# A change to a kernel

A Trainium2 kernel in raw Bass. Each change is traced through the code before it is run; then its result is given, and at the end why.

## The inputs

From the reference program:

~~~python
D_MODEL = 1024
BATCH = 1
SEQ = 512
DEPTH = 2
GRID_W = 64
D_MIX = D_MODEL
ATTN_WIDTH = D_MIX // 2
SSD_WIDTH = D_MIX - ATTN_WIDTH
HEAD_DIM = 64
N_Q_HEADS = ATTN_WIDTH // HEAD_DIM
N_KV_HEADS = 2
KV_WIDTH = N_KV_HEADS * HEAD_DIM
Q_BLOCK = 128
ROPE_THETA = 10000.0
ROPE_AXIS_DIM = HEAD_DIM // 2
SSD_HEAD_DIM = 64
SSD_HEADS = SSD_WIDTH // SSD_HEAD_DIM
SSD_GROUPS = 2
D_STATE = 128
D_CONV = 5
CONV_PAD = D_CONV // 2
CHUNK = 128
CONV_CH = SSD_WIDTH + 2 * SSD_GROUPS * D_STATE
DT_MIN = 0.001
DT_MAX = 0.1
D_IN_PROJ = ATTN_WIDTH + 2 * KV_WIDTH + SSD_WIDTH + CONV_CH + 2 * SSD_HEADS
D_FF = -(-8 * D_MODEL // (3 * 256)) * 256
EPS = 1e-6
DEPTH_2 = 1
HG_HEADS = 8
HG_HEAD_DIM = 128
HG_WIDTH = HG_HEADS * HG_HEAD_DIM
HG_CHUNK = 64
LRU_WIDTH = D_MODEL
LRU_HEADS = 8
LRU_HEAD_DIM = LRU_WIDTH // LRU_HEADS
LRU_CONV = 4
LRU_C = 8.0
CONV_WIDTH = D_MODEL
CONV_KERNEL = 31
N_BRANCH = 3
D_FF_2 = 2816
_first_inputs = second_inputs
_narrow_inputs = second_inputs
def setup_inputs(seed=0):
    out = dict(first_inputs(seed))
    for name, value in second_inputs(seed + 1).items():
        if name != "x":
            out[name + "_2"] = value
    return out
def setup_inputs(seed=0):
    import zlib
    import numpy as np
    out = dict(_drawn_inputs(seed))
    spreads = {}
    factors = {'q_norm_w': 8.0,
     'k_norm_w': 8.0,
     'cv_dw_b_2': 3.15,
     'cv_ln_g_2': 5.155,
     'cv_ln_b_2': 5.108}
    for name, (base, spread) in spreads.items():
        noise = np.random.default_rng([zlib.crc32(name.encode()), seed]).standard_normal(out[name].shape)
        drawn = base * np.exp(spread * noise) if base else spread * noise
        out[name] = __import__('jax').numpy.asarray(drawn.astype(out[name].dtype))
    for name, factor in factors.items():
        out[name] = (out[name] * factor).astype(out[name].dtype)
    return out
~~~

## The kernel

This version passes the check below. Parts that the changes do not touch are left out, as marked.

~~~python
import numpy as np
import concourse.bass as bass
from concourse import mybir
F32 = mybir.dt.float32
F32R = mybir.dt.float32r
U8 = mybir.dt.uint8
ALU = mybir.AluOpType
ACT = mybir.ActivationFunctionType
AX = mybir.AxisListType.X
P = 128
T = 512
D = 1024
DT = 8
FT = 22
NH = 8
CH = 4
RAW = 4
# ... lines 18 to 23 stand in the diff
MIX_PART = {"hf": 1024, "hq": 0, "hg": 3072, "ca": 6144, "cb": 7168}
MIX_ORDER = [(what, j + i) for j in range(0, 6, 2) for group in (("hf",), ("hq",), ("hg",), ("ca", "cb")) for i in range(2) for what in group]
MIX_ORDER += [(what, j) for group in (("hf", "hq", "hg"), ("ca", "cb")) for j in (6, 7) for what in group]
IN_ORDER = (4, 0, 10, 11, 12, 13, 14, 15, 1, 2, 3, 16, 17)
TINY = 2.0 ** -63
NORM_FFN = (1, 3, 5, 7)
ADD_FFN = (1, 3, 4, 6)
ADD_SCALE = (1.0, 1.0, 1.0, 1.0, 0.5, 1.0, 0.5)
AFTER_FFN = {2: 0, 5: 1, 6: 2, 8: 3}
AFTER_NORM = {1: 2, 3: 5, 5: 6, 7: 8}
# ... lines 34 to 42 stand in the diff
def plan():
    s = []
    def fm(name, i, c0, rows=((0, DT),)):
        for r0, nr in rows:
            s.append((name, i, r0, nr, c0, P))
    def tm(name, i, c0):
        for r0 in range(0, DT, 2):
            s.append((name, i, r0, 2, c0, 512))
    down = ((0, 8), (8, 8), (16, 6))
# ... lines 52 to 110 left out
SIGNALS = (
    "act_bsig act_bt act_ca act_cbsig act_chain act_conv0 act_cv0 act_cvout act_cvsilu act_dexp act_half act_spread "
    "act_ex act_exp act_fk act_ga act_gact act_gelu act_gln act_gm act_gsilu act_gsq act_high act_lx "
    "act_mu act_prs act_own act_pt act_qsilu act_raw act_root5 act_rooted act_silu act_sof act_square act_tanh act_v act_xb0 "
    "act_xhigh act_uhi act_xsilu act_xta act_yv act_yz act_zsilu dve_acc dve_add dve_cen dve_chain dve_conv dve_cscale "
    "dve_cu dve_da dve_dt dve_gd dve_gi dve_goff dve_gs dve_gt dve_gyb dve_hv dve_low dve_low0 act_high0 dve_mask "
# ... lines 117 to 123 stand in the diff
    "rmm": (("pe", 0.86),), "swap": (("sp", 1.8),), "kdup": (("sp", 3.0),), "xT": (("pe", 0.45),), "bT": (("pe", 0.45),), "dtT": (("pe", 0.45),),
    "vT": (("pe", 0.45),), "zT": (("pe", 0.45),), "cums": (("pe", 0.6),), "st": (("pe", 0.87),), "sc": (("pe", 0.45),),
    "run": (("pe", 0.9),), "runa": (("dve", 0.75),), "runb": (("dve", 0.75),), "dec": (("pe", 1.0),), "off": (("pe", 0.87),), "yt": (("pe", 1.75),), "ytc": (("act", 0.6),), "yb": (("pe", 0.45),), "qk": (("pe", 1.2),), "pT": (("pe", 0.45),),
    "pv": (("pe", 0.95),), "lp": (("pe", 0.65),), "near": (("pe", 0.45),), "far": (("pe", 0.9),), "ro": (("pe", 2.1),), "romm": (("pe", 0.86),),
    "gates": (("pe", 1.72),), "mean": (("pe", 0.86),), "cmm": (("pe", 0.86),), "macc": (("dve", 0.7),), "cacc": (("dve", 0.7),),
    "high": (("act", 1.04),), "uhi": (("act", 0.71),), "hhi": (("act", 0.62),), "sq": (("act", 0.61),), "root": (("act", 1.4),),
    "silu": (("act", 0.6),), "fhi": (("act", 0.62),), "zsilu": (("act", 0.65),), "conv0": (("act", 0.69),),
    "xsilu": (("act", 0.69),), "raw": (("act", 0.61),), "v": (("act", 1.0),), "rsq": (("act", 0.6),),
    "rroot": (("act", 1.35),), "xta": (("act", 0.75),), "bt": (("act", 0.61),), "ex": (("act", 0.7),),
# ... lines 133 to 139 left out
    "low": (("dve", 1.23),), "ulo": (("dve", 0.75),), "scale": (("dve", 0.75),), "hlo": (("dve", 0.7),), "acc": (("dve", 0.7),),
    "gs": (("dve", 0.7),), "mul": (("dve", 0.7),), "flo": (("dve", 0.7),), "add": (("dve", 1.5),), "xscale": (("dve", 0.75),),
    "conv": (("dve", 3.2),), "dt": (("dve", 0.5),), "rcs": (("dve", 1.5),), "rope": (("dve", 1.4),), "xtd": (("dve", 0.7),),
    "dta": (("dve", 0.3), ("act", 0.5), ("dve", 0.2), ("act", 0.3), ("dve", 1.0)), "dte": (("dve", 0.4),),
    "xd": (("dve", 0.7),), "stadd": (("dve", 1.0),), "mask": (("dve", 0.7),), "xc": (("dve", 1.4),),
    "w": (("dve", 0.7),), "ya": (("pool", 1.1),), "goff": (("dve", 1.5),), "gyb": (("dve", 1.5),), "zout": (("dve", 0.7),),
    "yz": (("act", 0.65), ("dve", 0.75)), "max": (("dve", 0.7),), "nrm": (("dve", 0.2),), "prs": (("act", 0.66),),
    "yv": (("act", 0.35), ("dve", 0.35)), "hv": (("dve", 0.75),),
    "cu": (("dve", 0.7),), "rf": (("dve", 1.1),), "tots": (("dve", 1.8),), "up": (("dve", 0.75),),
# ... lines 149 to 160 stand in the diff
}
AHEAD = 1.0
PR_OF = [i % 3 if i < 8 else (3, 4, 2, 0, 1)[(i - 8) % 5] for i in range(4 * NH)]
PR_BEFORE = {i: max(k for k in range(i) if PR_OF[k] == PR_OF[i]) for i in range(4 * NH) if PR_OF[i] in PR_OF[:i]}
TOKEN_BLOCKS = (((0, 0), (1, 0), (2, 0), (3, 0)), ((0, 1), (0, 2), (0, 3), (1, 1)),
                ((1, 2), (1, 3), (2, 1), (3, 1)), ((2, 2), (3, 2), (2, 3), (3, 3)))
class Order:
# ... lines 168 to 173 left out
        self.bank, self.after = {}, {}
        self.emptied, self.bank_end, self.held = {b: [] for b in range(8)}, [0.0] * 8, set()
# ... lines 176 to 178 left out
        self.slot_of, self.final, self.low, self.rhs, self.token = {}, {}, {}, {}, {}
        self.x = {}
        self.x_now = [("xload", j) for j in range(DT)]
        self.chains, self.filler, self.pace = [], [], 0.1
    def add(self, *step):
        group = GROUP.get(step[0], step[0])
        self.count[group] = self.n[step] = self.count.get(group, 0) + 1
        self.steps.append(step)
        t = self.now
        if FUNCTIONS.get(step[0], self.functions) != self.functions:
            self.functions = FUNCTIONS[step[0]]
            self.engine_end["act"] += 1.28
        for engine, us in TIMES.get(step[0], ()):
            t = self.engine_end[engine] = max(t, self.engine_end[engine]) + us
            if engine == "pe":
                self.now = t
            t += HANDOVER
        self.end[step] = t
        return step
    def take(self, key, ring="main"):
        self.run(lambda: any(b not in self.held for b in self.ring[ring]))
        b = min((b for b in self.ring[ring] if b not in self.held), key=lambda b: self.bank_end[b])
        self.held.add(b)
        self.bank[key], self.after[key] = b, self.emptied[b]
    def free(self, key, *evictions):
        b = self.bank[key]
        self.held.discard(b)
        self.emptied[b] = list(evictions)
        self.bank_end[b] = max(self.end[step] for _, step in evictions)
# ... lines 208 to 216 left out
    def split(self, k, high):
        yield from self.until(high)
        self.low[k] = self.add("low", k)
        self.load()
    def slot(self, name, i, r0, c0):
        k = self.next_slot
        self.next_slot += 1
        s = self.slots[k]
        assert s[:3] + (s[4],) == (name, i, r0, c0), (s, name, i, r0, c0)
        self.advance()
        self.run(lambda: k in self.low)
        return k
    def release(self):
        self.used += 1
        self.advance()
    def spawn(self, chain):
        self.chains.append([self.now, chain])
# ... lines 234 to 239 left out
    def beat(self):
        while any(c[0] <= self.now for c in self.chains):
            self.resume(min(self.chains, key=lambda c: c[0]))
            self.fill(self.now)
        self.fill(self.now)
# ... lines 245 to 268 left out
    def added(self, *steps):
        while any(s not in self.n for s in steps):
            yield 0.1
    def room(self, count=1, ring="side"):
        while sum(b not in self.held and self.bank_end[b] <= self.now for b in self.ring[ring]) < count:
            yield 0.1
# ... lines 275 to 277 left out
        for r0, nr in rows:
# ... lines 279 to 285 left out
        self.final[p] = k
# ... lines 287 to 306 left out
        for r0 in range(0, DT, 2):
# ... lines 308 to 316 left out
        self.final[p] = k
# ... lines 318 to 327 left out
    def new_x(self, m, j):
# ... lines 329 to 332 left out
        self.x["sq", m, j] = x
        self.add("sq", m, j)
        if m != 8:
            self.add("ulo", m, j)
        if j > 0 and (m, j) != (8, DT - 1):
# ... lines 338 to 345 stand in the diff
        count = 2 if m in (*TOKEN_NORM, 5) else 1
        if m == 5:
            yield 1.6
        yield from self.room(count)
        for t in range(count):
            self.take(("sum", m, t), "side")
        yield self.add("sum", m)
        done = self.add("root", m)
# ... lines 354 to 363 left out
        self.x_now[j] = self.add("add", a, j)
# ... lines 365 to 368 left out
    def ffn(self, f, gate, up, down, i, up0):
# ... lines 370 to 374 left out
        for j in range(FT):
# ... lines 376 to 381 left out
            self.free(("up", f, j), ("dve_mul", self.add("mul", f, j)))
            self.add("fhi", f, j)
            self.add("flo", f, j)
            if m == 5 and 4 <= j < 4 + DT:
# ... lines 386 to 393 stand in the diff
            yield from self.until(("rmm", l, t - 1))
        yield self.add("rsq", l, t)
        yield from self.room()
        self.take(("rmm", l, t), "side")
        yield self.add("rmm", l, t)
        if t > 0:
            yield from self.until(("rope", l, t - 1))
        root = self.add("rroot", l, t)
# ... lines 402 to 415 left out
    def head_chunk(self, l, i):
# ... lines 417 to 423 left out
        exp = self.add("exp", l, i)
# ... lines 425 to 466 left out
    def conv(self, l, j):
# ... lines 468 to 472 left out
        done = self.add("conv", l, j)
# ... lines 474 to 512 left out
    def ssd_states(self, l):
# ... lines 514 to 518 left out
        ex = self.add("ex", l)
# ... lines 520 to 522 left out
        for d in range(2):
            done = self.add("xd", l, 0, d)
        yield done
        for n in range(3):
            yield from self.room(2)
            for d in range(2):
                self.take(("st", l, n, d), "side")
                done = self.add("st", l, n, d)
# ... lines 531 to 534 left out
            for d in range(2):
                done = self.add("stadd", l, n, d)
# ... lines 537 to 539 left out
    def ssd_decay(self, l):
# ... lines 541 to 551 left out
        for c in range(CH):
# ... lines 553 to 558 left out
            for i in range(4):
                dexp = self.add("dexp", l, c, i)
# ... lines 561 to 641 left out
        self.ring.update(main=(4, 5, 6), side=(0, 1, 2, 3, 7))
# ... lines 643 to 656 left out
        self.ring.update(main=tuple(range(8)), side=tuple(range(8)))
# ... lines 658 to 667 left out
        self.ring.update(main=(0, 1, 2, 3), side=(4, 5, 6, 7))
# ... lines 669 to 693 left out
    def crossed(self, j):
# ... lines 695 to 719 left out
        root = self.add("roroot", j)
# ... lines 721 to 812 left out
    def center(self):
# ... lines 814 to 832 left out
        root = self.add("croot")
# ... lines 834 to 881 left out
        self.ring.update(main=(0, 1, 2, 3, 4, 5), side=(6, 7))
# ... lines 883 to 887 left out
        self.ring.update(main=(0, 1, 2, 3), side=(4, 5, 6, 7))
# ... lines 889 to 943 left out
    def whole(self):
# ... lines 945 to 955 left out
        for j in range(0, DT, 2):
# ... lines 957 to 967 left out
            for kind, i in (("sq", j - 2), ("sq", j - 1), ("acc", j - 2), ("acc", j - 1)):
                if i > 0 or i == 0 and kind == "sq":
                    self.add(kind, 0, i)
        for kind, i in (("sq", DT - 2), ("sq", DT - 1), ("acc", DT - 2), ("acc", DT - 1)):
            self.add(kind, 0, i)
        self.next_split = SPL
        for _ in range(RAW):
            self.load()
        for l in range(2):
# ... lines 977 to 988 stand in the diff
    o = Order().whole()
    n = o.n
    at, nvec = columns()
# ... lines 992 to 999 left out
    X = sb("X", 0, [DT, T])
    WR = sb("WR", 16, [RAW, SLOT])
    WHI = sb("WHI", 32, [SPL, SLOT], F32R)
    WLO = sb("WLO", 48, [SPL, SLOT], F32R)
    CON = sb("CON", 64, [7, P])
# ... lines 1005 to 1015 left out
    ACC = sb("ACC", 204, [T])
    SQF, SQ, HF = two_by_two("SQF", 74)
    RS = sb("RS", 82, [T])
    HHI = sb("HHI", 84, [DT, T], F32R)
    HLO = sb("HLO", 100, [DT, T], F32R)
    YHI = sb("YHI", 116, [DT, T], F32R)
    YLO = sb("YLO", 132, [DT, T], F32R)
    FHI = sb("FHI", 116, [FT, T], F32R)
    FLO = sb("FLO", 160, [FT, T], F32R)
# ... lines 1025 to 1029 left out
    XBC = sb("XBC", 164, [DT, T])
# ... lines 1031 to 1069 left out
    MLO = sb("MLO", 148, [DT, T], F32R)
    MHI = sb("MHI", 164, [DT, T], F32R)
    CVA = sb("CVA", 148, [2, T])
# ... lines 1073 to 1092 left out
    PS = [nc.alloc_psum_tensor(f"PS{i}", [P, 512], F32) for i in range(8)]
    IDN, ONES, BONES, TRIF, TRIB, UP, LOW = (CON[:, i, :] for i in range(7))
    def vec(name, i=0, n=1):
        return VEC[:, at[name] + i:at[name] + i + n]
    S = {name: nc.alloc_semaphore(name) for name in SIGNALS}
    s_head, s_con, s_rope, s_hb, s_out, s_spill, s_lim, s_part, s_keys = (nc.alloc_semaphore(x) for x in ("s_head", "s_con", "s_rope", "s_hb", "s_out", "s_spill", "s_lim", "s_part", "s_keys"))
# ... lines 1099 to 1106 left out
    for _, _, _, nr, _, ncol in o.slots:
        offset.append(offset[-1] + P * nr * ncol)
    def norm_weight(m, j):
        if m == 5:
            return W45[:, j:j + 1]
        return VEC[:, NORM_COLUMN[m] + j:NORM_COLUMN[m] + j + 1]
    def rooted(q, m):
        if m == 5:
            q.wait_ge(S["dve_root5"], 2)
        else:
            q.wait_ge(S["act_rooted"], n["root", m])
    def col(l, name, i=0, count=1):
        return VEC[:, at[name, l] + i:at[name, l] + i + count]
    def slot_tiles(k):
        part = slice(0 if k else 512, o.slots[k][3] * o.slots[k][5])
        return WR[:, k % RAW, part], WHI[:, k % SPL, part], WLO[:, k % SPL, part]
    def weights(k):
        size = o.slots[k][3] * o.slots[k][5]
        hi, lo = WHI[:, k % SPL, 0:size], WLO[:, k % SPL, 0:size]
        return (x.rearrange("p (r c) -> p r c", r=o.slots[k][3]) for x in (hi, lo))
# ... lines 1127 to 1143 left out
        def wait_ge(self, sem, value):
            if self.passed.get(id(sem), 0) < value:
                self.passed[id(sem)] = value
                self.engine.wait_ge(sem, value)
    def weights_split(q, k):
        q.wait_ge(S["dve_low"], n[o.low[k]])
    def emptied(q, key):
        for signal, step in o.after[key]:
            q.wait_ge(S[signal], n[step])
    def done(q, p):
        q.wait_ge(S["pe_slot"], o.final[p] + 1)
    def done_chunk(q, p, c):
        if c == CH - 1:
            q.wait_ge(S["pe_slot"], o.final[p] + 1)
        else:
            q.wait_ge(S["pe_token"], (CH - 1) * (DT // 2 * o.token[p] + DT // 2 - 1) + c + 1)
    def x_ready(q, made):
        kind, i, *j = made if made[0] != "xload" else (made[0], 0, made[1])
        if kind == "xload":
            q.wait_ge(s_x[j[0]], 16)
        elif kind == "back":
            q.wait_ge(s_back[j[0]], 16 * (i + 1))
        elif kind == "add":
            q.wait_ge(S["dve_add"], n[made])
        else:
            q.wait_ge(S["dve_xscale"], n[made])
    def tensor_engine(e):
# ... lines 1171 to 1177 left out
        q.wait_ge(S["dve_warm"], 1)
        for _ in range(3):
            e.matmul(PS[7][:, :], WARM[:, 0:P], WARM[:, :], start=True, stop=True)
        for step in o.steps:
            kind, *a = step
            if kind == "row":
                p, r = a
                k, i, nr = o.slot_of[p, r]
                out = PS[o.bank[p]][:, :]
                hi, lo = weights(k)
                first, final = r == 0, k == o.final[p] and i == nr - 1
# ... lines 1189 to 1193 left out
                if right == "H":
                    xhi, xlo = HHI[:, r, :], HLO[:, r, :]
                    q.wait_ge(S["dve_xlow"], n["hlo", of[0], r])
# ... lines 1197 to 1199 left out
                elif right == "split" and of[0] == 3:
                    xhi, xlo = MHI[:, r, :], MLO[:, r, :]
                    q.wait_ge(S["dve_xlow"], n["yls", 3, r])
                elif right == "F":
                    xhi, xlo = FHI[:, r, :], FLO[:, r, :]
                    q.wait_ge(S["dve_xlow"], n["flo", of[0], r])
                else:
# ... lines 1207 to 1211 left out
                    elif right == "heads":
                        q.wait_ge(S["dve_xlow"], n["ylo", r])
                    else:
                        q.wait_ge(S["dve_xlow"], n["yls", of[0], r])
# ... lines 1216 to 1218 left out
                if i == nr - 1:
                    t.then_inc(S["pe_slot"], 1)
                elif p[0] == "raw" and p[2] == 1 and r % 2:
                    t.then_inc(S["pe_urow"], 1)
            elif kind == "trow":
                p, r0, c = a
                k = o.slot_of[p, r0]
                hi, lo = weights(k)
# ... lines 1227 to 1229 left out
                for i in range(2):
# ... lines 1231 to 1233 left out
                    elif c == 0:
                        weights_split(q, k)
                    q.wait_ge(S["dve_ulo"], n["ulo", o.rhs[p][1], r])
                    xhi, xlo = HHI[:, r, c * P:(c + 1) * P], HLO[:, r, c * P:(c + 1) * P]
                    e.matmul(out, xhi, hi[:, i, :], start=r == 0, stop=False)
                    e.matmul(out, xhi, lo[:, i, :], start=False, stop=False)
                    t = e.matmul(out, xlo, hi[:, i, :], start=False, stop=r == DT - 1)
                t.then_inc(S["pe_slot" if c == CH - 1 else "pe_token"], 1)
# ... lines 1242 to 1253 stand in the diff
                q.wait_ge(S["dve_acc"], n["acc", m, DT - 1])
                emptied(q, ("sum", m, 0))
                if m in TOKEN_NORM:
                    emptied(q, ("sum", m, 1))
                    for c in range(CH):
                        e.matmul(PS[o.bank["sum", m, 1]][:, c:c + 1], ACC[:, c * P:(c + 1) * P], ONES[:, 0:1], start=True, stop=True)
                elif m == 5:
                    emptied(q, ("sum", m, 1))
                    e.matmul(PS[o.bank["sum", m, 1]][:, :], ONES, HF[:, 1, :], start=True, stop=True)
                e.matmul(PS[o.bank["sum", m, 0]][:, :], ONES, ACC[:, :], start=True, stop=True).then_inc(S["pe_ones"], 1)
            elif kind == "rmm":
                l, t = a
                emptied(q, step)
                q.wait_ge(S["act_square"], n["rsq", l, t])
                e.matmul(PS[o.bank[step]][:, :], BONES, SGB[:, 0, :], start=True, stop=True).then_inc(S["pe_ones"], 1)
            elif kind == "dtT" or kind == "vT":
                l, t = a[0], 0 if kind == "dtT" else 1
                q.wait_ge(S["act_raw"], n["raw", l, t])
                transposes(step, [RQ[:, t, c * P:(c + 1) * P] for c in range(CH)]).then_inc(S["pe_turn"], 1)
            elif kind == "xT":
                l, b = a
                q.wait_ge(S["act_xsilu"], n["xsilu", l, 3])
                transposes(step, [XBC[:, i, c * P:(c + 1) * P] for i, c in TOKEN_BLOCKS[b]]).then_inc(S["pe_turn"], 1)
            elif kind == "bT":
                l, h = a
                q.wait_ge(S["act_xsilu"], n["xsilu", l, 5])
                transposes(step, [XBC[:, 4 + i, (2 * h + c) * P:(2 * h + c + 1) * P] for c in range(2) for i in range(2)]
                           ).then_inc(S["pe_turn"], 1)
            elif kind == "cums":
                l, = a
                emptied(q, step)
                q.wait_ge(S["dve_da"], n["dta", l])
# ... lines 1286 to 1289 left out
            elif kind == "st":
# ... lines 1291 to 1298 left out
                t.then_inc(S["pe_st"], 1)
            elif kind == "sc":
# ... lines 1301 to 1306 left out
                t.then_inc(S["pe_sc"], 1)
            elif kind == "run":
                l, d, g = a
                emptied(q, step)
                q.wait_ge(S["dve_da"], n["dta", l])
# ... lines 1312 to 1337 left out
            elif kind == "yt":
# ... lines 1339 to 1348 left out
                t.then_inc(S["pe_yt"], 1)
# ... lines 1350 to 1417 left out
            elif kind == "ro":
# ... lines 1419 to 1425 left out
                kw = {"skip_group_check": True}
# ... lines 1427 to 1432 left out
                e.matmul(out[:, 3 * P:T], v[3], SAC[:, j % 2, 3, :], start=False, stop=True, **kw).then_inc(S["pe_ro"], 1)
            elif kind == "romm":
                emptied(q, step)
                q.wait_ge(S["act_square"], n["rosq", a[0]])
                e.matmul(PS[o.bank[step]][:, :], ONES, SQ[:, 0, :], start=True, stop=True).then_inc(S["pe_ones"], 1)
# ... lines 1438 to 1445 left out
            elif kind == "mean":
                emptied(q, step)
                q.wait_ge(S["dve_macc"], n["macc", 7])
                e.matmul(PS[o.bank[step]][:, :], ONES, LMU[:, :], start=True, stop=True).then_inc(S["pe_ones"], 1)
            elif kind == "cmm":
                emptied(q, step)
                q.wait_ge(S["dve_cacc"], n["cacc", 7])
                e.matmul(PS[o.bank[step]][:, :], ONES, HF[:, 1, :], start=True, stop=True).then_inc(S["pe_ones"], 1)
    def scalar_engine(e):
        q = Waits(e)
        own = [0]
        def settle(instruction):
            own[0] += 1
            instruction.then_inc(S["act_own"], 1)
            q.wait_ge(S["act_own"], own[0])
        def inverse_root(dst, src, count, eps, signal):
            settle(e.activation(dst, src, ACT.Ln, bias=eps, scale=1.0 / count))
            e.activation(dst, dst, ACT.Exp, scale=-0.5).then_inc(S[signal], 1)
# ... lines 1464 to 1466 left out
        for step in o.steps:
# ... lines 1468 to 1475 left out
            elif kind == "high":
                k, = a
                raw, hi, lo = slot_tiles(k)
                q.wait_ge(s_w[k % RAW], 16 * (k // RAW + 1))
                if k >= SPL:
                    q.wait_ge(S["pe_slot"], k - SPL + 1)
                e.copy(hi, raw).then_inc(S["act_high"], 1)
            elif kind == "uhi":
# ... lines 1484 to 1487 left out
                e.activation(HHI[:, j, :], X[:, j, :], ACT.Copy, scale=norm_weight(m, j)).then_inc(S["act_uhi"], 1)
            elif kind == "sq":
                m, j = a
                x_ready(q, o.x[step])
                if m in AFTER_FFN:
                    q.wait_ge(S["dve_mul"], n["mul", AFTER_FFN[m], FT - 1])
                if m == 6:
                    q.wait_ge(S["dve_xscale"], n["xscale", 4, DT - 1])
                if j >= 2 and m == 5:
                    q.wait_ge(S["dve_acc"], n["acc", m, j - 1])
                elif j >= 3:
                    q.wait_ge(S["dve_acc"], n["acc", m, j - 2])
# ... lines 1500 to 1504 left out
                e.activation(dst, X[:, j, :], ACT.Square).then_inc(S["act_square"], 1)
            elif kind == "root":
                m, = a
                q.wait_ge(s_con, 32)
                q.wait_ge(S["pe_ones"], n["sum", m])
                total = PS[o.bank["sum", m, 0]][:, :]
                if m == 5:
                    settle(e.activation(ACC[:, :], total, ACT.Ln, bias=vec("eps"), scale=1.0 / D))
                    e.activation(RS[:, :], ACC[:, :], ACT.Exp, scale=-1.0).then_inc(S["act_root5"], 1)
                    settle(e.activation(ACC[:, :], ACC[:, :], ACT.Exp, scale=-0.5))
                    q.wait_ge(S["dve_root5"], 1)
                    settle(e.activation(RS[:, :], RS[:, :], ACT.Ln, bias=vec("eps"), scale=1.0 / D))
                    e.activation(RS[:, :], RS[:, :], ACT.Exp, scale=-0.5).then_inc(S["act_rooted"], 1)
                elif m in TOKEN_NORM:
                    e.activation(RS[:, :], total, ACT.Ln, bias=vec("eps"), scale=1.0 / D)
                    settle(e.activation(RSC[:, :], PS[o.bank["sum", m, 1]][:, 0:CH], ACT.Ln, bias=vec("eps"), scale=1.0 / D))
                    e.activation(RSC[:, :], RSC[:, :], ACT.Exp, scale=-0.5)
# ... lines 1522 to 1527 stand in the diff
                if m == 6:
                    q.wait_ge(S["pe_slot"], o.slot_of[o.after[step]] + 1)
                elif j < DT - 2:
                    q.wait_ge(S["pe_urow"], 3 * (m // 2) + j // 2 + 1)
                else:
                    q.wait_ge(S["pe_slot"], o.final["raw", m // 2, 1] + 1)
                e.copy(HHI[:, j, :], HF[:, j % 2, :]).then_inc(S["act_xhigh"], 1)
            elif kind == "silu":
                f, j = a
                q.wait_ge(S["dve_gs"], n["gs", f, j])
                e.activation(SQ[:, j % 2, :], SQ[:, j % 2, :], ACT.Silu).then_inc(S["act_silu"], 1)
            elif kind == "fhi":
                f, j = a
                q.wait_ge(S["dve_mul"], n["mul", f, j])
                e.copy(FHI[:, j, :], HF[:, j % 2, :]).then_inc(S["act_xhigh"], 1)
            elif kind == "zsilu":
# ... lines 1544 to 1547 left out
                q.wait_ge(S["act_rooted"], n["root", 2 * l])
# ... lines 1549 to 1557 left out
            elif kind == "raw":
                l, t = a
                done(q, ("raw", l, t))
                if t == 4:
                    q.wait_ge(S["pe_turn"], n["dtT", l])
                elif t == 5:
                    q.wait_ge(S["pe_turn"], n["vT", l])
# ... lines 1565 to 1567 left out
            elif kind == "v":
                l, = a
                q.wait_ge(S["pe_turn"], n["vT", l])
                q.wait_ge(S["act_rooted"], n["root", 2 * l])
# ... lines 1572 to 1574 left out
            elif kind == "rsq":
                l, t = a
                q.wait_ge(S["act_raw"], n["raw", l, 2 + t])
                q.wait_ge(S["dve_xlow"], n["hlo", 2 * l, DT - 1])
                if t > 0:
                    q.wait_ge(S["pe_ones"], n["rmm", l, t - 1])
                e.activation(SGB[:, 0, :], RQ[:, (2 + t) % 4, :], ACT.Square).then_inc(S["act_square"], 1)
            elif kind == "rroot":
# ... lines 1583 to 1585 left out
                q.wait_ge(S["pe_ones"], n["rmm", l, t])
                inverse_root(RRS[:, :], PS[o.bank["rmm", l, t]][:, :], 64, vec("eps"), "act_rooted")
            elif kind == "xta":
                l, b = a
                got = PS[o.bank["xT", l, b]]
                q.wait_ge(S["pe_turn"], n["xT", l, b])
# ... lines 1592 to 1599 left out
            elif kind == "bt":
                l, h = a
                q.wait_ge(S["pe_turn"], n["bT", l, h])
# ... lines 1603 to 1614 left out
            elif kind == "dexp":
                l, c, i = a
                q.wait_ge(S["pe_dec"], n["dec", l, c])
                if c >= 2:
                    q.wait_ge(S["pe_yt"], n["yt", l, c - 2])
                e.activation(DE[:, c % 2, :, i, :], PS[o.bank["dec", l, c, i]][:, :].rearrange("p (u t) -> p u t", u=4),
                             ACT.Exp).then_inc(S["act_dexp"], 1)
            elif kind == "ytc":
                l, c = a
                q.wait_ge(S["pe_yt"], n["yt", l, c])
# ... lines 1625 to 1839 left out
            elif kind == "cvsilu":
                j, = a
                q.wait_ge(S["dve_cscale"], n["cscale", j])
                e.activation(CU[:, j, :], CU[:, j, :], ACT.Silu, bias=vec("cvn", j), scale=vec("cvg", j)).then_inc(S["act_cvsilu"], 1)
    def vector_engine(e):
        q = Waits(e)
        e.memset(WARM[:, :], 0.0).then_inc(S["dve_warm"], 1)
        own = [0]
        def settle(instruction):
            own[0] += 1
            instruction.then_inc(S["dve_own"], 1)
            q.wait_ge(S["dve_own"], own[0])
        q.wait_ge(s_head, 16)
        for step in o.steps:
# ... lines 1854 to 1857 left out
            elif kind == "low":
                k, = a
                raw, hi, lo = slot_tiles(k)
                q.wait_ge(S["act_high"], n["high", k])
                e.tensor_tensor(lo, raw, hi.bitcast(F32), ALU.subtract).then_inc(S["dve_low"], 1)
# ... lines 1863 to 1873 left out
            elif kind == "acc":
                m, j = a
                q.wait_ge(S["act_square"], n["sq", m, j])
                if j > 1:
                    q.wait_ge(S["dve_acc"], n["acc", m, j - 1])
                if m == 5:
                    e.tensor_tensor(HF[:, 1, :], HF[:, 1, :], SQ[:, 1, :], ALU.add)
                    e.tensor_tensor(ACC[:, :], ACC[:, :], SQ[:, 0, :], ALU.add).then_inc(S["dve_acc"], 1)
                else:
                    e.tensor_tensor(ACC[:, :], ACC[:, :], SQ[:, j % 2, :], ALU.add).then_inc(S["dve_acc"], 1)
            elif kind == "root" and a[0] == 5:
                q.wait_ge(S["act_root5"], 1)
                e.tensor_tensor(RS[:, :], RS[:, :], PS[o.bank["sum", 5, 1]][:, :], ALU.mult).then_inc(S["dve_root5"], 1)
                q.wait_ge(S["act_rooted"], n[step])
                e.tensor_tensor(RS[:, :], RS[:, :], ACC[:, :], ALU.mult).then_inc(S["dve_root5"], 1)
            elif kind == "scale":
                m, j = a
                q.wait_ge(S["act_rooted"], n["root", m])
                x_ready(q, o.x[step])
                if j >= 2:
                    q.wait_ge(S["dve_xlow"], n["hlo", m, j - 2])
                e.scalar_tensor_tensor(HF[:, j % 2, :], X[:, j, :], norm_weight(m, j), RS[:, :], ALU.mult, ALU.mult).then_inc(S["dve_scale"], 1)
            elif kind == "xscale":
                m, j = a
                q.wait_ge(S["act_rooted"], n["root", 5 if m == 4 else m])
# ... lines 1899 to 1902 left out
                e.scalar_tensor_tensor(X[:, j, :], X[:, j, :], norm_weight(m, j), ACC[:, :] if m == 4 else RS[:, :],
                                       ALU.mult, ALU.mult).then_inc(S["dve_xscale"], 1)
            elif kind == "hlo":
                m, j = a
                q.wait_ge(S["act_xhigh"], n["hhi", m, j])
                e.tensor_tensor(HLO[:, j, :], HF[:, j % 2, :], HHI[:, j, :].bitcast(F32), ALU.subtract).then_inc(S["dve_xlow"], 1)
            elif kind == "gs":
# ... lines 1910 to 1914 left out
                e.tensor_tensor(SQ[:, j % 2, :], PS[o.bank["gate", f, j]][:, :], RS[:, :], ALU.mult).then_inc(S["dve_gs"], 1)
            elif kind == "mul":
# ... lines 1917 to 1921 left out
                e.tensor_tensor(HF[:, j % 2, :], SQ[:, j % 2, :], PS[o.bank["up", f, j]][:, :], ALU.mult).then_inc(S["dve_mul"], 1)
            elif kind == "flo":
                f, j = a
                q.wait_ge(S["act_xhigh"], n["fhi", f, j])
                e.tensor_tensor(FLO[:, j, :], HF[:, j % 2, :], FHI[:, j, :].bitcast(F32), ALU.subtract).then_inc(S["dve_xlow"], 1)
            elif kind == "add":
                g, j = a
                done(q, ("out", g, j))
                x_ready(q, o.x[step])
                got = PS[o.bank["out", g, j]][:, :]
                if g in ADD_FFN:
                    rooted(q, NORM_FFN[ADD_FFN.index(g)])
                    if j > 0:
                        q.wait_ge(S["dve_add"], n[step] - 1)
# ... lines 1936 to 1941 stand in the diff
                settle(e.tensor_scalar(QNS[:, :], col(l, "qn", 0, 2), 0.125, None, ALU.mult))
            elif kind == "conv":
                l, j = a
                q.wait_ge(S["act_conv0"], n["conv0", l, j])
                acc, src = XBC[:, j, :], PS[o.bank["xbc", l, j]]
                for k, s in ((0, -2), (1, -1), (3, 1), (4, 2)):
                    lo, hi = max(0, -s), T - max(0, s)
                    t = e.scalar_tensor_tensor(acc[:, lo:hi], src[:, lo + s:hi + s], col(l, "cw", 8 * k + j), acc[:, lo:hi],
# ... lines 1950 to 1953 left out
            elif kind == "dt":
                l, = a
                q.wait_ge(S["pe_turn"], n["dtT", l])
                q.wait_ge(S["act_rooted"], n["root", 2 * l])
# ... lines 1958 to 1971 left out
            elif kind == "rope":
# ... lines 1973 to 1976 left out
                q.wait_ge(S["act_rooted"], n["rroot", l, t])
                e.tensor_tensor(dst, SGB[:, 2, :], RRS[:, :], ALU.mult).then_inc(S["dve_rope"], 1)
            elif kind == "xtd":
                l, b = a
                q.wait_ge(S["pe_turn"], n["xT", l, 1])
# ... lines 1982 to 2000 left out
            elif kind == "dte":
                l, = a
                q.wait_ge(S["act_ex"], n["ex", l])
# ... lines 2004 to 2006 left out
            elif kind == "xd":
# ... lines 2008 to 2011 left out
                if m > 0:
                    q.wait_ge(S["pe_st"], n["st", l, m - 1, d])
                e.tensor_tensor(by_head((XCD, XCE)[d][:, :]), by_head(XST[:, c, :]), heads_by(DTE[:, c, 8 * d:8 * d + 8]),
                                ALU.mult).then_inc(S["dve_xd"], 1)
            elif kind == "stadd":
# ... lines 2017 to 2019 left out
                q.wait_ge(S["pe_st"], n["st", l, m, d])
# ... lines 2021 to 2168 left out
                    e.tensor_tensor(qk, qk, totals(j, 1), ALU.mult).then_inc(S["dve_up"], 1)
# ... lines 2170 to 2176 left out
                    e.tensor_tensor(x, x, over, ALU.mult).then_inc(S["dve_up"], 1)
# ... lines 2178 to 2181 left out
                    e.tensor_scalar(kk[:, 0:P], kk[:, 0:P], total[:, 1:2], None, ALU.mult).then_inc(S["dve_up"], 1)
# ... lines 2183 to 2203 left out
                e.tensor_tensor(YLO[:, j, :], HF[:, 0, :], YHI[:, j, :].bitcast(F32), ALU.subtract).then_inc(S["dve_xlow"], 1)
            elif kind == "tap":
                j, s = a
                acc = CVA[:, j % 2, :]
# ... lines 2208 to 2253 left out
            elif kind == "yls":
# ... lines 2255 to 2257 left out
                lo, hi = (MLO, MHI) if x == 3 else (YLO, YHI)
                e.tensor_tensor(lo[:, j, :], src, hi[:, j, :].bitcast(F32), ALU.subtract).then_inc(S["dve_xlow"], 1)
# ... lines 2260 to 2278 left out
            elif kind == "cscale":
                j, = a
                q.wait_ge(S["act_rooted"], n["croot",])
                q.wait_ge(S["dve_cen"], n["cen", j])
                e.tensor_tensor(CU[:, j, :], CU[:, j, :], RS[:, :], ALU.mult).then_inc(S["dve_cscale"], 1)
    def gpsimd_engine(e):
        q = Waits(e)
        for step in o.steps:
            kind, *a = step
            if kind == "spill":
                for done_x in o.x[step]:
                    x_ready(q, done_x)
                e.dma_start(xkeep, X[:, :, :].rearrange("p a b -> p (a b)")).then_inc(s_spill, 16)
# ... lines 2292 to 2295 left out
            elif kind == "back":
# ... lines 2297 to 2300 left out
                elif j == 0:
                    q.wait_ge(S["dve_xlow"], n["yls", 1, 7])
                e.dma_start(X[:, j, :], xkeep[:, j * T:(j + 1) * T]).then_inc(s_back[j], 16)
            elif kind == "ya":
# ... lines 2305 to 2312 left out
                else:
                    q.wait_ge(S["pe_st"], n["st", l, 2, 1])
                e.tensor_tensor(by_head(YA[:, :]), by_head(XST[:, c, :]), heads_by(col(l, "dsk", 0, 8)), ALU.mult).then_inc(S["pool_ya"], 1)
            elif kind == "rf":
                j, = a
                if j < 2:
                    done(q, ("hf", j))
                    e.memset(SAD[:, j, :, :], 0.0)
                    e.memset(SAC[:, j, :, :], 0.0).then_inc(S["pool_sac"], 1)
    def sync_engine(e):
        q = Waits(e)
        e.dma_start(VEC[:, 0:DT], vecs[:, 0:DT]).then_inc(s_head, 16)
        for step in o.steps:
            kind, *a = step
            if kind == "xin":
                j, = a
                e.dma_start(X[:, j, :], xin[:, j, :]).then_inc(s_x[j], 16)
# ... lines 2330 to 2335 left out
            elif kind == "load":
# ... lines 2337 to 2341 left out
                part = slice(0 if k else 512, size)
                e.dma_start(WR[:, k % RAW, part], src[:, part]).then_inc(s_w[k % RAW], 16)
            elif kind == "tables":
                l, = a
                if l > 0:
                    q.wait_ge(S["pe_slot"], o.final["out", 1, 7] + 1)
# ... lines 2348 to 2363 left out
            elif kind == "vectors":
                q.wait_ge(S["pe_slot"], o.final["out", 4, 7] + 1)
                e.dma_start(HB[:, :], hbias).then_inc(s_hb, 16)
                e.dma_start(MSF[:, :, :], masks).then_inc(s_hb, 16)
            elif kind == "gwload":
                j, = a
                if j < 2:
                    q.wait_ge(S["dve_up"], n["up", 6, LAST])
# ... lines 2372 to 2381 stand in the diff
        block.tensor(tensor_engine)
        block.vector(vector_engine)
        block.scalar(scalar_engine)
        block.gpsimd(gpsimd_engine)
# ... lines 2386 to 2415 left out
    for name, i, r0, nr, c0, ncol in plan():
# ... lines 2417 to 2468 left out
~~~

## The check

Each version is built for the chip and then run in the instruction-level simulator with its race detector on. The run must end, and the outputs must be finite and agree with the reference within bounds. A version can fail by a data race, a semaphore race, a deadlock, NaN or inf, wrong values, a read of memory that it has not written, or a refusal by the build. The simulator fills memory that was never written with NaN and refuses most reads of bytes that still belong to an earlier tile.

## Change 1, to the kernel above

~~~diff
--- before.py
+++ after.py
@@ -18,6 +18,7 @@
 SPL = 4
 LOOK = 3
 SLOT = 1024
+HALVES = (slice(0, T // 2), slice(T // 2, T))
 LEVELS = (1, 2, 4, 8, 16, 32, 64)
 LAST = len(LEVELS) + 2
 TAPS = 31
@@ -34,9 +35,11 @@
 TOKEN_NORM = (0, 2, 6)
 GROUP = {
     **dict.fromkeys(["dtT", "vT", "xT", "bT", "zT", "pT"], "turn"),
-    **dict.fromkeys(["sum", "rmm", "romm", "cmm", "mean"], "ones"),
-    **dict.fromkeys(["sq", "rsq", "rosq", "csq"], "square"),
-    **dict.fromkeys(["root", "rroot", "roroot", "croot"], "rooted"),
+    **dict.fromkeys(["add", "hadd"], "add"),
+    **dict.fromkeys(["xscale", "hscale"], "xscale"),
+    **dict.fromkeys(["sum", "hsum", "rmm", "romm", "cmm", "mean"], "ones"),
+    **dict.fromkeys(["sq", "hsq", "rsq", "rosq", "csq"], "square"),
+    **dict.fromkeys(["root", "hroot", "rroot", "roroot", "croot"], "rooted"),
     **dict.fromkeys(["hlo", "flo", "ylo", "yls"], "xlow"),
     **dict.fromkeys(["hhi", "fhi", "yhi", "yhs"], "xhigh"),
 }
@@ -117,7 +120,7 @@
     "dve_macc dve_cacc dve_max dve_merge dve_mul dve_nrm dve_own dve_pick dve_runb pe_run dve_rf dve_rf0 "
     "dve_rcs dve_root5 dve_rope dve_ry dve_scale dve_stadd dve_tap dve_ulo dve_w dve_w45 dve_xbt dve_xc dve_xd dve_xlow dve_xscale "
     "dve_xtd pool_ya dve_yl dve_yv dve_yz dve_zout pe_cums pe_dec pe_gates pe_lp pe_off pe_ones pe_pv pe_qk "
-    "pe_ro pe_sc pe_slot pe_st pe_token pe_turn pe_yb pe_yt act_ytc pool_sac pe_far pe_near dve_up dve_tots dve_warm pe_urow "
+    "pe_ro pe_sc pe_half pe_slot pe_st pe_token pe_turn pe_yb pe_yt act_ytc pool_sac pe_far pe_near dve_up dve_tots dve_warm pe_urow "
 ).split()
 TIMES = {
     "row": (("pe", 0.68),), "trow": (("pe", 1.36),), "sum": (("pe", 0.9),), "sumx": (("pe", 0.86),),
@@ -149,12 +152,14 @@
     "pick": (("dve", 0.45),), "spread": (("act", 0.8),), "half": (("act", 0.8),), "ry": (("dve", 1.6),),
     "ylo": (("dve", 0.7),), "tap": (("dve", 0.75),), "xbt": (("dve", 2.5),), "ldecay": (("act", 0.7),), "lclip": (("dve", 1.1),),
     "llog": (("act", 1.4),), "ldiff": (("dve", 0.7),), "lmult": (("act", 0.65),), "lscan": (("dve", 1.95),), "yl": (("dve", 0.7),), "merge": (("dve", 1.1),),
+    "hrow": (("pe", 0.36),), "hadd": (("dve", 0.9),), "hsq": (("act", 0.45),), "hsum": (("pe", 0.5),),
+    "hroot": (("act", 1.0),), "hscale": (("dve", 0.42),),
     "yls": (("dve", 0.7),), "cen": (("dve", 0.7),), "cscale": (("dve", 0.7),),
 }
 HANDOVER = 0.2
 LOG_EXP = "natural_log_exp_and_others"
 FUNCTIONS = {
-    **dict.fromkeys("root rroot dta ex dexp gsq exp small rln dd eb roroot ldecay llog lmult croot".split(), LOG_EXP),
+    **dict.fromkeys("root hroot rroot dta ex dexp gsq exp small rln dd eb roroot ldecay llog lmult croot".split(), LOG_EXP),
     **dict.fromkeys("silu zsilu xsilu cvsilu qsilu gsilu".split(), "silu"),
     **dict.fromkeys("fk qsig gsig cbsig gact bsig".split(), "sigmoid"),
     "gelu": "gelu",
@@ -338,8 +343,9 @@
             self.add("acc", m, j)
     def sum_ahead(self):
         yield ("acc", 8, DT - 2)
-        yield from self.room()
+        yield from self.room(2)
         self.take(("sum", 8, 0), "side")
+        self.take(("sum", 8, 1), "side")
         self.add("sumx", 8)
     def mean_square(self, m):
         yield from self.until(("acc", m, DT - 1))
@@ -386,8 +392,41 @@
                 self.x["xscale", 4, j - 4] = self.x_now[j - 4]
                 self.x_now[j - 4] = self.add("xscale", 4, j - 4)
         for j in range(DT):
+            if (f, j) == (len(NORM_FFN) - 1, DT - 1):
+                self.last_tile(f, down, i, j)
+                continue
             self.product(("out", ADD_FFN[f], j), ("F", f), down, i, j * P, ((0, 8), (8, 8), (16, 6)))
             self.add_to_x(ADD_FFN[f], AFTER_NORM[m], j)
+    def last_tile(self, f, down, i, j):
+        p = ("out", ADD_FFN[f], j)
+        self.rhs[p] = ("F", f)
+        self.take((*p, 0))
+        self.take((*p, 1))
+        for r0, nr in ((0, 8), (8, 8), (16, 6)):
+            k = self.slot(down, i, r0, j * P)
+            for r in range(nr):
+                self.slot_of[p, r0 + r] = (k, r, nr)
+                self.add("hrow", p, r0 + r, 0)
+                self.beat()
+        self.final[p] = k
+        self.spawn(self.last_half(0))
+        for r in range(FT):
+            _, i, nr = self.slot_of[p, r]
+            self.add("hrow", p, r, 1)
+            if i == nr - 1:
+                self.release()
+            self.beat()
+        self.spawn(self.last_half(1))
+    def last_half(self, h):
+        self.add("hadd", h)
+        yield self.add("hsq", h)
+        yield from self.added(("sumx", 8))
+        yield self.add("hsum", h)
+        self.add("hroot", h)
+        for j in range(DT):
+            self.add("hscale", h, j)
+            if j % 2:
+                self.add("hstore", h, j - 1)
     def rotated(self, l, t):
         self.spawn(self.turned(l, t))
         if t > 0:
@@ -977,12 +1016,6 @@
             self.block1(l)
         self.block2()
         self.run()
-        self.add("sum", 8)
-        self.free(("sum", 8, 0), ("act_rooted", self.add("root", 8)))
-        for j in range(DT):
-            self.x["xscale", 8, j] = self.x_now[j]
-            self.x["store", j] = self.x_now[j] = self.add("xscale", 8, j)
-            self.add("store", j)
         assert self.next_slot == len(self.slots)
         return self
 def build(nc, xkeep, stream, xin, vecs, consts, masks, limits, rope, hbias, gates, out):
@@ -1242,12 +1275,30 @@
             elif kind == "sumx":
                 m, = a
                 q.wait_ge(S["dve_acc"], n["acc", m, DT - 2])
-                emptied(q, ("sum", m, 0))
-                e.matmul(PS[o.bank["sum", m, 0]][:, :], ONES, ACC[:, :], start=True, stop=False)
-            elif kind == "sum" and a[0] == 8:
-                m, = a
-                q.wait_ge(S["act_square"], n["sq", m, DT - 1])
-                e.matmul(PS[o.bank["sum", m, 0]][:, :], ONES, SQ[:, (DT - 1) % 2, :], start=False, stop=True).then_inc(S["pe_ones"], 1)
+                for h in range(2):
+                    emptied(q, ("sum", m, h))
+                    e.matmul(PS[o.bank["sum", m, h]][:, HALVES[h]], ONES, ACC[:, HALVES[h]], start=True, stop=False)
+            elif kind == "hrow":
+                p, r, h = a
+                k, i, nr = o.slot_of[p, r]
+                out, part = PS[o.bank[*p, h]], HALVES[h]
+                hi, lo = weights(k)
+                if r == 0:
+                    emptied(q, (*p, h))
+                if i == 0 and h == 0:
+                    weights_split(q, k)
+                q.wait_ge(S["dve_xlow"], n["flo", o.rhs[p][1], r])
+                e.matmul(out[:, part], hi[:, i, :], FHI[:, r, part], start=r == 0, stop=False)
+                e.matmul(out[:, part], hi[:, i, :], FLO[:, r, part], start=False, stop=False)
+                t = e.matmul(out[:, part], lo[:, i, :], FHI[:, r, part], start=False, stop=r == FT - 1)
+                if h == 0 and r == FT - 1:
+                    t.then_inc(S["pe_half"], 1)
+                elif h == 1 and i == nr - 1:
+                    t.then_inc(S["pe_slot"], 1)
+            elif kind == "hsum":
+                h, = a
+                q.wait_ge(S["act_square"], n["hsq", h])
+                e.matmul(PS[o.bank["sum", 8, h]][:, HALVES[h]], ONES, SQ[:, (DT - 1) % 2, HALVES[h]], start=False, stop=True).then_inc(S["pe_ones"], 1)
             elif kind == "sum":
                 m, = a
                 q.wait_ge(s_con, 32)
@@ -1522,6 +1573,16 @@
                     e.activation(RS[:, :], RS[:, :], ACT.Exp, scale=-0.5).then_inc(S["act_rooted"], 1)
                 else:
                     inverse_root(RS[:, :], total, D, vec("eps"), "act_rooted")
+            elif kind == "hsq":
+                h, = a
+                q.wait_ge(S["dve_add"], n["hadd", h])
+                q.wait_ge(S["dve_acc"], n["acc", 8, DT - 3])
+                e.activation(SQ[:, (DT - 1) % 2, HALVES[h]], X[:, DT - 1, HALVES[h]], ACT.Square).then_inc(S["act_square"], 1)
+            elif kind == "hroot":
+                h, = a
+                q.wait_ge(S["pe_ones"], n["hsum", h])
+                q.wait_ge(S["dve_xlow"], n["flo", 3, FT - 1])
+                inverse_root(HF[:, 1, HALVES[h]], PS[o.bank["sum", 8, h]][:, HALVES[h]], D, vec("eps"), "act_rooted")
             elif kind == "hhi":
                 m, j = a
                 q.wait_ge(S["dve_scale"], n["scale", m, j])
@@ -1936,6 +1997,29 @@
                     settle(e.tensor_tensor(HF[:, 0, :], got, RS[:, :], ALU.mult))
                     got = HF[:, 0, :]
                 e.scalar_tensor_tensor(X[:, j, :], got, ADD_SCALE[g], X[:, j, :], ALU.mult, ALU.add).then_inc(S["dve_add"], 1)
+            elif kind == "hadd":
+                h, = a
+                part, p = HALVES[h], ("out", ADD_FFN[-1], DT - 1)
+                if h == 0:
+                    q.wait_ge(S["pe_half"], 1)
+                else:
+                    done(q, p)
+                x_ready(q, o.x_now[DT - 1])
+                rooted(q, NORM_FFN[-1])
+                q.wait_ge(S["dve_add"], n["add", ADD_FFN[-1], DT - 2])
+                settle(e.tensor_tensor(HF[:, 0, part], PS[o.bank[*p, h]][:, part], RS[:, part], ALU.mult))
+                e.scalar_tensor_tensor(X[:, DT - 1, part], HF[:, 0, part], ADD_SCALE[ADD_FFN[-1]], X[:, DT - 1, part], ALU.mult,
+                                       ALU.add).then_inc(S["dve_add"], 1)
+            elif kind == "hscale":
+                h, j = a
+                part = HALVES[h]
+                q.wait_ge(S["act_rooted"], n["hroot", h])
+                if j == DT - 1:
+                    q.wait_ge(S["dve_add"], n["hadd", h])
+                else:
+                    x_ready(q, o.x_now[j])
+                e.scalar_tensor_tensor(X[:, j, part], X[:, j, part], norm_weight(8, j), HF[:, 1, part], ALU.mult,
+                                       ALU.mult).then_inc(S["dve_xscale"], 1)
             elif kind == "qns":
                 l, = a
                 q.wait_ge(s_con, 32)
@@ -2372,10 +2456,10 @@
                 else:
                     q.wait_ge(S["pe_gates"], n["gates", j - 2])
                 e.dma_start(GW[:, j % 2, :], gates[j, :, :]).then_inc(s_gw[j % 2], 16)
-            elif kind == "store":
-                j, = a
-                x_ready(q, o.x[step])
-                e.dma_start(out[:, j * T:(j + 1) * T], X[:, j, :]).then_inc(s_out, 16)
+            elif kind == "hstore":
+                h, j = a
+                q.wait_ge(S["dve_xscale"], n["hscale", h, j + 1])
+                e.dma_start(out.rearrange("p (j t) -> p j t", j=DT)[:, j:j + 2, HALVES[h]], X[:, j:j + 2, HALVES[h]]).then_inc(s_out, 16)
         q.wait_ge(s_out, 16 * DT)
     with nc.Block() as block:
         block.sync(sync_engine)
~~~

### Trace

1. Hunks in order.
- `HALVES`: token slices 0:256 and 256:512.
- `GROUP`: hadd joins "add", hscale "xscale", hsum "ones", hsq "square", hroot "rooted".
- New semaphore `pe_half`; `TIMES` and `FUNCTIONS` entries for the new kinds.
- `sum_ahead`: takes two side banks, ("sum",8,0) and ("sum",8,1).
- `ffn`: (f,j)=(3,7) goes to `last_tile`: two banks (*p,0), (*p,1), 22 hrow per half; `last_half` adds hadd, hsq, hsum, hroot, 8 hscale, 4 hstore.
- `whole`: old sum 8, root 8, xscale 8 and store removed.
- TensorE: sumx per half; hrow; hsum.
- ScalarE: hsq writes `SQ[:, 1, half]`; hroot writes `HF[:, 1, half]`.
- VectorE: hadd (HF[:,0], X[:,7]); hscale (X[:,j]).
- Sync: hstore replaces store, on `s_out`.

2. Does the schedule build? p = ("out", 6, 7). `last_tile` calls `self.slot` three times with no `release` between; releases come in the second loop at r = 7, 15, 21. With used = k0, the third slot k0+2 needs a split; SPL = 4, LOOK = 3. The "high" of k0+2 waits `pe_slot` ≥ k0−1, met by tile 6, so three slots fit in WHI at once. The body of `advance` is left out, so how far it looks ahead is not shown. k0+2 is the final slot of the plan, so no later load needs the delayed release. The rebinding of `i` in the second loop comes after the last use of `i` in `self.slot`, and j = 7 is the last trip of the caller. `sum_ahead` is spawned in lines left out; its first line refers to ("acc",8,6), which belongs to tile 6 and still exists. Banks: two for the tile, two for the sum; tiles 0 to 6 free theirs at "add". The last ring update, which is printed, has main (0, 1, 2, 3) and side (4, 5, 6, 7).

3. Counters against increments. `pe_slot`: hrow increments at h = 1, i = nr−1: three times, giving k0+1, k0+2, k0+3; `done(q, p)` waits `o.final[p] + 1` = k0+3, reached by the last matmul. `pe_half`: one increment at h = 0, r = 21, one wait for 1. hadd, hsq, hsum, hroot, hscale each increment the semaphore of their group once, on one engine, in step order. sumx is in no group and increments nothing. `s_out`: h = 0,1 × j−1 = 0,2,4,6 gives 8 DMAs, 128 = `16 * DT`; only the full count is waited on, so early completions cannot meet it.

4. PSUM groups. Half 0 accumulates in bank (*p,0), columns 0:256, `start=r == 0` on the first matmul only, 66 matmuls, stop at r = 21. Half 1 does the same in its own bank. The Trainium skill (PSUM — Partial Sum Buffer) states that a first matmul clears the written-bits of its whole bank and that two engines on one bank collide; could hadd 0 reading during hrow half 1 collide? The banks differ: `take` adds each to `held` and nothing frees them. The same holds for the sums: sumx starts each half in its own bank, hsum h adds `SQ[:,1,half]` with start=False; hroot 0 reads bank ("sum",8,0) while hsum 1 writes ("sum",8,1). `emptied` guards all four banks before their first write. hsum follows sumx through `added(("sumx", 8))`, and matmuls complete in program order per the same page.

5. hrow operands. `weights_split` runs at i = 0, h = 0, for r = 0, 8, 16; half 1 reuses slots already waited for on TensorE. `FHI[:, r, part]`, `FLO[:, r, part]` follow `dve_xlow` ≥ n["flo",3,r], and flo waits on fhi. Moving width 256, fp32r slice offset 1024 bytes, output fp32 inside one bank. The three products hi·FHI, hi·FLO, lo·FHI are the split sum.

6. hadd writes `HF[:, 0, part]`. Earlier users: add (6,6) wrote HF[:,0,:] and read it in the instruction that increments `dve_add`; hadd waits `n["add", 6, 6]`. fhi and flo reads of HF[:,0] (j = 20) precede flo 21, which precedes `pe_half` through hrow r = 21. hadd 1 uses columns 256:512, disjoint from hadd 0. `settle` orders the product before its read. `RS` comes from `rooted(q, 7)`, and hroot now writes HF, so RS stays intact for hadd 1; the choice of destination closes that hazard. `o.x_now[7]` is never updated by the new code: it remains the add of a = 5, the right predecessor. Scale `ADD_SCALE[6]` = 0.5.

7. hsq h writes `SQ[:, 1, half]`. The previous content is sq(8,5), read by acc(8,5); the wait `n["acc", 8, DT - 3]` is exactly that. Is silu/mul use of SQ[:,1] finished? mul 21 → fhi → flo 21 → hrow → `pe_half` → hadd → hsq. X[:,7,half] is read after `dve_add` ≥ n["hadd",h]. The sum is ACC (squares 0 to 6, waited as acc(8,6)) plus square 7.

8. hroot writes `HF[:, 1, half]`. Last readers: fhi(3,21) and flo(3,21), j % 2 = 1; the wait `n["flo", 3, FT - 1]` covers flo, and flo waited on fhi. Does SQ alias HF? `two_by_two("SQF", 74)` is left out; with RS at 82, 8 KiB holds SQ[2] and HF[2] side by side. Ln then Exp are separated by `settle`; `vec("eps")` was loaded long before. Divisor D matches the removed root.

9. hscale overwrites `X[:, j, part]` in place; who still reads it? For j ≤ 6, sq(8,j) on ScalarE: sq → acc(8,j) → acc(8,6) (chain `dve_acc`) → sumx wait on TensorE → hsum's increment → hroot → `act_rooted` → hscale. sq(8,0) writes before acc(8,1), and `act_square` counts in order, so it is covered. For j = 7, hsq h → hsum h → hroot h. Writes: `x_ready(o.x_now[j])` is add (6,j), since hscale leaves x_now unchanged; j = 7 waits hadd h. hscale(0,·) and hadd 1 touch different columns. Both SBUF inputs start at partition 0.

10. hstore(h,j) reads X[:, j:j+2, half] and waits only hscale(h,j+1). Is hscale(h,j) done? It was added directly before on the same counter, n one lower, and it increments `dve_xscale` itself, so the count n(j+1) needs both increments. Shapes: `out` viewed [128,8,512], slice [128,2,256] on both sides, 1 KiB runs, 8 disjoint destinations covering everything.

11. Deadlock: every wait names a step added earlier: hadd 0 is spawned after the half-0 rows, hadd 1 after the half-1 rows. add(6,6) and acc(8,5) must be added before hadd 0 and hsq 0; `add_to_x` is left out, but it is called before `last_tile`, with 22 beats between. Removed waits (among them sum 8 on `act_square`, root 8 on `pe_ones`, xscale on `act_rooted`, store on xscale) are each replaced per half.

12. No fault follows from the printed lines. The riskiest new access is hroot's write to `HF[:, 1, HALVES[h]]`, closed by `q.wait_ge(S["dve_xlow"], n["flo", 3, FT - 1])`; next the in-place hscale, closed by `act_rooted`. The residual risk lies in the unprinted `advance` and `add_to_x`. The version is expected to pass.

Verdict before the run: it passes the check (chance of passing: 80 in 100).

### Result

The version passed the check. It also gave the right result on a Trainium2 chip.

## Why change 1 passed

A near version failed with a data race:

~~~text
PsumBankConflict: PSUM bank conflict (core 0): DVE READ(PS0) and the earlier PE WRITE(PS0) both use PSUM bank 0, partitions 0-31, and nothing orders them: the earlier instruction is PE instruction #12311 and engine DVE is only synchronized with PE instructions through #12302.
Prior Instruction I-15095 :  PE Matmult out=[dt.float32@PS0_set+256:[[512, 128], [1, 256]]] in=[dt.float32r@FHI_72_set+1280:[[11264, 128], [1, 256]], dt.float32r@WLO_52_set+3328:[[4096, 128], [1, 128]]] start_tensor_calc=False stop_tensor_calc=False tile_size=(128, 128) tile_position=(0, 0) 
[cut]
~~~

From that version to this one:

~~~diff
--- before.py
+++ after.py
@@ -344,6 +344,7 @@
     def sum_ahead(self):
         yield ("acc", 8, DT - 2)
-        yield from self.room()
+        yield from self.room(2)
         self.take(("sum", 8, 0), "side")
+        self.take(("sum", 8, 1), "side")
         self.add("sumx", 8)
     def mean_square(self, m):
@@ -400,5 +401,6 @@
         p = ("out", ADD_FFN[f], j)
         self.rhs[p] = ("F", f)
-        self.take(p)
+        self.take((*p, 0))
+        self.take((*p, 1))
         for r0, nr in ((0, 8), (8, 8), (16, 6)):
             k = self.slot(down, i, r0, j * P)
@@ -1274,20 +1276,20 @@
                 m, = a
                 q.wait_ge(S["dve_acc"], n["acc", m, DT - 2])
-                emptied(q, ("sum", m, 0))
-                e.matmul(PS[o.bank["sum", m, 0]][:, :], ONES, ACC[:, :], start=True, stop=False, skip_group_check=True)
+                for h in range(2):
+                    emptied(q, ("sum", m, h))
+                    e.matmul(PS[o.bank["sum", m, h]][:, HALVES[h]], ONES, ACC[:, HALVES[h]], start=True, stop=False)
             elif kind == "hrow":
                 p, r, h = a
                 k, i, nr = o.slot_of[p, r]
-                out, part = PS[o.bank[p]], HALVES[h]
+                out, part = PS[o.bank[*p, h]], HALVES[h]
                 hi, lo = weights(k)
-                if r == 0 and h == 0:
-                    emptied(q, p)
+                if r == 0:
+                    emptied(q, (*p, h))
                 if i == 0 and h == 0:
                     weights_split(q, k)
                 q.wait_ge(S["dve_xlow"], n["flo", o.rhs[p][1], r])
-                kw = {"skip_group_check": True}
-                e.matmul(out[:, part], hi[:, i, :], FHI[:, r, part], start=r == 0 and h == 0, stop=False, **kw)
-                e.matmul(out[:, part], hi[:, i, :], FLO[:, r, part], start=False, stop=False, **kw)
-                t = e.matmul(out[:, part], lo[:, i, :], FHI[:, r, part], start=False, stop=r == FT - 1, **kw)
+                e.matmul(out[:, part], hi[:, i, :], FHI[:, r, part], start=r == 0, stop=False)
+                e.matmul(out[:, part], hi[:, i, :], FLO[:, r, part], start=False, stop=False)
+                t = e.matmul(out[:, part], lo[:, i, :], FHI[:, r, part], start=False, stop=r == FT - 1)
                 if h == 0 and r == FT - 1:
                     t.then_inc(S["pe_half"], 1)
@@ -1297,6 +1299,5 @@
                 h, = a
                 q.wait_ge(S["act_square"], n["hsq", h])
-                e.matmul(PS[o.bank["sum", 8, 0]][:, HALVES[h]], ONES, SQ[:, (DT - 1) % 2, HALVES[h]], start=False, stop=h == 1,
-                         skip_group_check=True).then_inc(S["pe_ones"], 1)
+                e.matmul(PS[o.bank["sum", 8, h]][:, HALVES[h]], ONES, SQ[:, (DT - 1) % 2, HALVES[h]], start=False, stop=True).then_inc(S["pe_ones"], 1)
             elif kind == "sum":
                 m, = a
@@ -1582,5 +1583,5 @@
                 q.wait_ge(S["pe_ones"], n["hsum", h])
                 q.wait_ge(S["dve_xlow"], n["flo", 3, FT - 1])
-                inverse_root(HF[:, 1, HALVES[h]], PS[o.bank["sum", 8, 0]][:, HALVES[h]], D, vec("eps"), "act_rooted")
+                inverse_root(HF[:, 1, HALVES[h]], PS[o.bank["sum", 8, h]][:, HALVES[h]], D, vec("eps"), "act_rooted")
             elif kind == "hhi":
                 m, j = a
@@ -2007,5 +2008,5 @@
                 rooted(q, NORM_FFN[-1])
                 q.wait_ge(S["dve_add"], n["add", ADD_FFN[-1], DT - 2])
-                settle(e.tensor_tensor(HF[:, 0, part], PS[o.bank[p]][:, part], RS[:, part], ALU.mult))
+                settle(e.tensor_tensor(HF[:, 0, part], PS[o.bank[*p, h]][:, part], RS[:, part], ALU.mult))
                 e.scalar_tensor_tensor(X[:, DT - 1, part], HF[:, 0, part], ADD_SCALE[ADD_FFN[-1]], X[:, DT - 1, part], ALU.mult,
                                        ALU.add).then_inc(S["dve_add"], 1)
~~~

The change lets VectorE and ScalarE finish token half 0 while TensorE still accumulates half 1. `hadd` for h = 0 has one direct wait on TensorE, `q.wait_ge(S["pe_half"], 1)`, so its PSUM read overlaps the half-1 `hrow` matmuls. The rule comes from the Trainium skill (PSUM — Partial Sum Buffer): two engines on one bank and quadrant collide even at disjoint columns. The lines that keep this right are `self.take((*p, 0))` and `self.take((*p, 1))`, used through `PS[o.bank[*p, h]]` in both `hrow` and `hadd`. `take` puts each bank in `held`, so the halves get different banks.

The near version had `self.take(p)` and `PS[o.bank[p]]`, one bank for both halves. Its message names a PE matmul into `PS0_set+256`, 256 wide, reading `FHI` and `WLO`: the `lo[:, i, :]` matmul of a half-1 `hrow`. VectorE was synchronized through #12302 and the write is #12311, nine matmuls later, three rows of three; `FHI` offset 1280 = 2·512 + 256 is row 2, half 1. The message names the reader only as a VectorE read of PS0, and the instruction is cut. In the printed lines the VectorE read of that bank is the `hadd` product, and only h = 0 runs before the half-1 rows end.

The second sum bank, `self.take(("sum", 8, 1), "side")`, puts the `hroot` read of half 0 and the `hsum` write of half 1 in different banks, though `hsum` 1 already waits for `hsq` 1, which ScalarE runs after `hroot` 0; that pair alone was not run.

The trace in hindsight. Step 4 decided it: it asked whether hadd 0 could collide with the half-1 rows and closed the question on the two held banks, the place where the near version failed. Step 2 rested on left-out lines (`advance`, the spawn of `sum_ahead`), step 8 on a guessed layout of `two_by_two("SQF", 74)`, and step 11 on the unprinted `add_to_x`. The pass settles these doubts: three slots split before any release, four banks were available, and add (6,6) and acc (8,5) were scheduled.

To carry over. When a matmul output is split into column halves so that another engine reads one half while TensorE writes the other, check that each half has its own PSUM bank in the allocation and at every writer and reader; disjoint columns of one bank still collide.
